# A change to a kernel

A Trainium2 kernel in Tile. Each change is traced through the code before it is run; then its result is given, and at the end why.

## The inputs

From the reference program:

~~~python
D_MODEL = 1024
BATCH = 1
SEQ = 128
DEPTH = 2
DEC_BATCH = 1
DEC_SEQ = 1024
PAST_LEN = 128
GRID_W = 64
HEAD_DIM = 64
BRANCH_WIDTH = D_MODEL // 2
A_HEADS = BRANCH_WIDTH // HEAD_DIM
A_KV_HEADS = A_HEADS // 4
A_GROUP = A_HEADS // A_KV_HEADS
B_GROUPS = 4
B_GROUP_WIDTH = BRANCH_WIDTH // B_GROUPS
POOL_WINDOWS = (2, 4, 8, 16)
C_HEADS = BRANCH_WIDTH // HEAD_DIM
C_WIDTH = C_HEADS * HEAD_DIM
NA_ROWS = 8
NA_COLS = 16
D_HEADS = 8
D_NOPE = 64
D_ROPE = 32
D_V = 64
D_WIDTH = D_HEADS * D_V
D_Q_LORA = 384
D_KV_LORA = 256
Q_BLOCK = 128
ROPE_THETA = 10000.0
EPS = 1e-6
N_EVEN = (DEPTH + 1) // 2
N_ODD = DEPTH // 2
EVEN_IN_SIZES = (A_HEADS * HEAD_DIM, A_KV_HEADS * HEAD_DIM, A_KV_HEADS * HEAD_DIM, BRANCH_WIDTH, BRANCH_WIDTH, BRANCH_WIDTH)
ODD_IN_SIZES = (C_WIDTH, C_WIDTH, C_WIDTH, C_WIDTH, D_Q_LORA, D_KV_LORA, D_ROPE, D_WIDTH)
EVEN_IN = sum(EVEN_IN_SIZES)
ODD_IN = sum(ODD_IN_SIZES)
kernel_name = 'hybrid_flow_prefix_trunk_step'
~~~

The reference program's inputs, by name, type and shape:

~~~text
x_prompt: float32 [1, 128, 1024]
x_sample: float32 [1, 1024, 1024]
cache_a_k: float32 [1, 1, 128, 2, 64]
cache_a_v: float32 [1, 1, 128, 2, 64]
cache_c_k: float32 [1, 1, 128, 8, 64]
cache_c_v: float32 [1, 1, 128, 8, 64]
cache_d_ckv: float32 [1, 1, 128, 256]
cache_d_kpe: float32 [1, 1, 128, 32]
c: float32 [1, 1024]
c_ctx: float32 [1024]
w_mod: float32 [2, 1024, 3072]
b_mod: float32 [2, 3072]
g_pre: float32 [2, 1024]
g_post: float32 [2, 1024]
w_in_e: float32 [1, 1024, 2304]
a_q_norm: float32 [1, 64]
a_k_norm: float32 [1, 64]
b_map: float32 [1, 4, 128, 128]
b_scale: float32 [1, 512]
w_out_e: float32 [1, 1024, 1024]
w_in_o: float32 [1, 1024, 3232]
c_rpb: float32 [1, 8, 15, 31]
d_q_norm: float32 [1, 384]
d_w_uq: float32 [1, 384, 768]
d_kv_norm: float32 [1, 256]
d_w_ukv: float32 [1, 256, 1024]
w_out_o: float32 [1, 1024, 1024]
~~~

## The kernel

This version passes the check below. Parts that the changes do not touch are left out, as marked.

~~~python
from contextlib import ExitStack
import concourse.bass as bass
import concourse.tile as tile
from concourse import mybir
F32 = mybir.dt.float32
F32R = mybir.dt.float32r
AF = mybir.ActivationFunctionType
ALU = mybir.AluOpType
AX = mybir.AxisListType
PSUM = bass.MemoryType.PSUM
DRAM = bass.MemoryType.DRAM
D = 1024
# ... lines 13 to 17 left out
def f32(ap):
    return ap.bitcast(F32)
def weave(main, fill, frac=1.0):
# ... lines 21 to 42 left out
class Kern:
    def __init__(self, nc, tc, I, O, es):
        self.nc, self.tc, self.I, self.O, self.es = nc, tc, I, O, es
# ... lines 46 to 48 left out
        self.ps = es.enter_context(tc.tile_pool(name="ps", bufs=1, space=PSUM))
        self.tmp = self.pnp = self.Gd = None
    def S(self, shape, dt=F32, name="s"):
        return self.slab.tile(shape, dt, tag="s", bufs=NS_SLAB, name=name)
    def W(self, shape, dt=F32, name="w"):
        return self.slab.tile(shape, dt, tag="w", bufs=NW_SLAB, name=name)
    def A(self, name="pa"):
        return self.ps.tile([128, 512], F32, tag="A", bufs=NA, name=name)
    def B(self, name="pb"):
        return self.ps.tile([128, 512], F32, tag="B", bufs=8 - NA, name=name)
    C = B
    def T(self, shape, dt=F32, tag="t", bufs=2):
        pool = self.pnp if self.pnp is not None and tag in ("hf", "xss", "xs2", "xd", "xr") else self.tmp
        return pool.tile(shape, dt, tag=tag, bufs=bufs, name=tag)
    def K(self, shape, dt=F32, name="k"):
        return self.cst.tile(shape, dt, tag=name, bufs=1, name=name)
# ... lines 65 to 70 left out
    def mm(self, out, l, r, st=True, sp=True):
        self.nc.tensor.matmul(out=out, lhsT=l, rhs=r, start=st, stop=sp)
# ... lines 73 to 76 left out
    def tr(self, out, in_):
        n = in_.shape[0]
        self.nc.tensor.transpose(out, in_, self.ident[0:n, 0:n])
    def dma(self, out, in_):
        self.nc.sync.dma_start(out=out, in_=in_)
    def acopy(self, out, in_, scale=None):
        if scale is None:
            self.nc.scalar.copy(out=out, in_=in_)
        else:
            self.nc.scalar.activation(out=out, in_=in_, func=AF.Copy, scale=scale)
    def vcopy(self, out, in_):
        self.nc.vector.tensor_copy(out=out, in_=in_)
    def vtt(self, out, a, b, op=ALU.mult):
        self.nc.vector.tensor_tensor(out=out, in0=a, in1=b, op=op)
    def ptt(self, out, a, b, op=ALU.mult):
        self.nc.gpsimd.tensor_tensor(out=out, in0=a, in1=b, op=op)
    def stt(self, out, a, s, b, op0=ALU.mult, op1=ALU.mult):
        self.nc.vector.scalar_tensor_tensor(out=out, in0=a, scalar=s, in1=b, op0=op0, op1=op1)
    def vts(self, out, a, s1, s2=None, op0=ALU.mult, op1=ALU.add):
        if s2 is None:
            self.nc.vector.tensor_scalar(out=out, in0=a, scalar1=s1, scalar2=None, op0=op0)
        else:
            self.nc.vector.tensor_scalar(out=out, in0=a, scalar1=s1, scalar2=s2, op0=op0, op1=op1)
# ... lines 100 to 106 left out
        nc, I = self.nc, self.I
# ... lines 108 to 114 left out
    def setup(self):
        nc, I = self.nc, self.I
        self.ident = self.K([128, 128], name="ident")
        self.dma(self.ident, I["k_ident"])
        self.gpre = self.K([128, 2, 8], name="gpre")
        self.dma(self.gpre, I["g_pre"].rearrange("l (k p) -> p l k", p=128))
        self.eps = self.K([128, 1], name="eps")
        nc.vector.memset(self.eps, EPS)
        self.ones = self.K([128, 32], name="ones")
        nc.vector.memset(self.ones, 1.0)
        self.sh = [self.K([128, 8, 2], name=f"sh{l}") for l in range(2)]
        self.sc = [self.K([128, 8, 2], name=f"sc{l}") for l in range(2)]
        self.ggrow = [self.K([128, 256], name=f"ggrow{l}") for l in range(2)]
        self.oneh = self.K([128, 2, 128], F32R, name="oneh")
    def setup2(self):
# ... lines 130 to 137 stand in the diff
        self.dma(dst, bass.AP(tensor=src.tensor, offset=src.offset, ap=[[n, 4], [0, 32], [1, n]]))
    def mod_block_load(self, kp):
        r = []
        for i in range(2):
            for h in range(2):
# ... lines 143 to 145 left out
                r.append(t)
        return r
    def mod_block(self, kp, wt):
        ps = self.C("modps")
# ... lines 150 to 156 left out
    def mod_block_end(self, kp, ps, mrow):
        self.tr(ps[:, 128:256], mrow)
        v = ps[:, 128:256].rearrange("p (j r) -> p j r", j=4)
        ks = slice(2 * kp, 2 * kp + 2)
# ... lines 161 to 163 left out
    def mod_ss(self, l):
        I = self.I
# ... lines 166 to 178 left out
        def fin():
            ps = box["ps"]
            bm = self.W([128, 512], name="bm")
            self.bcast_rows(bm, I["b_mod"][l], 512)
            mrow = self.W([128, 512], name="mrow")
            self.vtt(mrow, ps, bm, ALU.add)
            box["m"] = mrow
# ... lines 186 to 194 left out
        L = [(1, lambda: load(0))]
# ... lines 196 to 200 left out
    def mod_gate(self, l, al=None):
        I = self.I
        al = al or self.W
# ... lines 204 to 213 left out
        def fin():
            bm = al([128, 2, 256], name="bg")
            self.bcast_rows(bm[:, 0], I["b_mod"][l, 2048:3072], 256)
            self.bcast_rows(bm[:, 1], I["g_post"][l], 256)
            self.vtt(self.ggrow[l], box["ps"][:, 0:256], bm[:, 0], ALU.add)
            self.vtt(self.ggrow[l], self.ggrow[l], bm[:, 1])
        L = [(1, lambda: load(0))]
# ... lines 221 to 239 left out
    def prenorm_k(self, l, g, k, xn, hi, lo, veng=False):
# ... lines 241 to 243 left out
        hf = self.T([128, 384], tag="hf")
# ... lines 245 to 294 left out
        C = [slice(512 * n, 512 * n + 512) for n in range(2)]
# ... lines 296 to 308 left out
        def fin():
            s2 = box["s2"]
            ss = self.T([128, 1], tag="xss")
            self.vtt(ss, s2[:, 0:1], s2[:, 1:2], ALU.add)
            r = self.rstd(ss, D, [128, 1], "x")
            for n in range(2):
                self.stt(x[:, C[n]], box["y"][1][:, n], r, x[:, C[n]], ALU.mult, ALU.add)
                store(x[:, C[n]], C[n])
        L = []
# ... lines 318 to 328 left out
        def p1():
            s2 = box["s2"]
            ss = self.T([128, 1], tag="xss")
            self.vtt(ss, s2[:, 0:1], s2[:, 1:2], ALU.add)
            box["r"] = self.rstd(ss, D, [128, 1], "x")
        def p2():
            y, x = box["y"], box["x"]
            for n in range(2):
                self.stt(y[:, n], box["a"][n], box["r"], gg[:, n])
                c = slice(512 * n, 512 * n + 512)
                self.vtt(x[:, c], x[:, c], y[:, n], ALU.add)
            put(x, y.rearrange("p a b -> p (a b)"))
        return [(1, p0), (1, p1), (1, p2)]
class Chunk:
    def __init__(self, kn, src, n, kt=8, alloc="w", veng=False):
        self.veng = veng
        self.kn, self.src, self.n, self.kt = kn, src, n, kt
        self.al = kn.W if alloc == "w" else kn.S
# ... lines 347 to 349 left out
    def load1(self, i, al=None):
# ... lines 351 to 361 left out
    def load(self, al=None):
# ... lines 363 to 371 left out
class Stream:
    def __init__(self, chunks):
        self.c, self.nl, self.ns = chunks, 0, 0
    def need(self, i):
        while self.ns <= min(i, len(self.c) - 1):
            self._load(self.ns)
            self.c[self.ns].split()
            self.ns += 1
# ... lines 380 to 396 left out
    t1 = kn.T([128, nt, nh, 64], tag="t1")
# ... lines 398 to 410 left out
def layer0(kn):
    nc, I, O = kn.nc, kn.I, kn.O
# ... lines 413 to 415 left out
    p1 = kn.open_tmp("t0")
# ... lines 417 to 422 left out
        kn.xnorm(xn[t], kn.W([128, 1024], name="sqx"), xn[t])
# ... lines 424 to 428 left out
    kn.bm0 = kn.W([128, 4, 128], name="bm0")
# ... lines 430 to 490 left out
    wl = Stream([Chunk(kn, w_in[:, 0:256], 256, veng=True), Chunk(kn, w_in[:, 256:512], 256, veng=True)])
# ... lines 492 to 522 left out
    for c, w in rt.values():
        for i in range(2):
            kn.ptt(c[:, i], cs[:, i], w[:, i, None, :].to_broadcast([128, 8, 64]))
    wl.need(0)
    wl._load(1)
    kvg(6, range(9))
    kvg(7, range(9))
    p1.__exit__(None, None, None)
# ... lines 531 to 544 stand in the diff
        k = kn.T([128, 4, 2, 64], tag="k", bufs=3)
        kb[i] = k
        if i < 2:
# ... lines 548 to 556 left out
    def kv2(i):
        k = kb[i]
        c, w = rt["k"]
        if i < 2:
            rope_tok(kn, k, 4, 2, c[:, 0, 4 * i:4 * i + 4], c[:, 1, 4 * i:4 * i + 4], [k])
        else:
            kn.ptt(k[:, 0], k[:, 0], w[:, 0, None, :].to_broadcast([128, 2, 64]))
            kn.dma(O[2][0, 0], k[:, 0])
# ... lines 565 to 593 stand in the diff
        q = kn.T([128, 2, 4, 64], tag="q")[:, 0:nt]
        heads_rms(kn, ps.rearrange("p (t h d) -> p t h d", h=4, d=64), q, (nt, 4))
        outs = [Qs[2 * c + i][:, t:t + nt, :].rearrange("p t (h d) -> p t h d", h=2) for i in range(2)]
        if t < 8:
            rope_tok(kn, q, nt, 4, rt["q"][0][:, 0, t:t + nt], rt["q"][0][:, 1, t:t + nt], outs)
        else:
            for i in range(2):
                kn.ptt(outs[i][:, 0], q[:, 0, 2 * i:2 * i + 2], w[:, 0, None, :].to_broadcast([128, 2, 64]))
    def q_main(c):
        L = []
        for t0 in range(0, 9, 2):
            nt = min(2, 9 - t0)
            box = {}
            def g(t, k0, k1, t0=t0, nt=nt, box=box):
# ... lines 608 to 611 left out
                for k in range(k0, k1):
                    kn.mm3(box["b"][:, 256 * t:256 * t + 256], hTh[k][:, x], hTl[k][:, x], ch.hi(k), ch.lo(k), k == 0, k == 7)
                if k1 == 8 and t == nt - 1:
                    q_evac(c, t0, nt, box["b"])
            for t in range(nt):
                for k0, k1 in ((0, 3), (3, 6), (6, 8)):
                    L.append((330 * (k1 - k0), lambda t=t, k0=k0, k1=k1, g=g: g(t, k0, k1)))
        return L
    def q_alloc(c):
        for i in range(2):
            Qs[2 * c + i] = kn.S([128, 9, 128], name=f"Q{2 * c + i}")
    gl = []
    for g in range(4):
        gl += [("u", g, 1280 + 128 * g), ("gb", g, 1792 + 128 * g)]
# ... lines 626 to 635 stand in the diff
    q_alloc(1)
    fill = mods[2:]
    fill = fill[:4] + [(1, lambda: gs._load(0))] + fill[4:]
    fill.insert(-5, (1, lambda: gs.need(0)))
    weave(q_main(1), fill, 0.9)
    p1.__exit__(None, None, None)
    p2 = kn.open_tmp("t0b")
    kn.oTs = [dict(), dict()]
# ... lines 644 to 647 left out
    kn.vcopy(bmh, bmr)
    kn.vtt(bml, bmr, f32(bmh), ALU.subtract)
# ... lines 650 to 653 left out
    kn.dma(icn, bass.AP(tensor=src.tensor, offset=src.offset, ap=[[0, 128], [1, 64]]))
    kn.oTp = kn.W([128, 8, 128], name="oTp")
    def ch_main(i, evac):
        L = []
# ... lines 658 to 671 left out
    def pool_mixer(g, u, up, put):
        w = 2 << g
        box = {}
        def chain(src, n):
            cur, lo, hi = src, 0, n + 16
            for s in range(g + 1):
# ... lines 678 to 682 left out
                lo, hi, cur = a, b, nxt
# ... lines 684 to 716 left out
    units = [UnitA(kn, p, hf, Qs, KH, KL, V) for p in range(4) for hf in range(2)]
    for i, (kind, g, _) in enumerate(gl):
        fill = [(1, lambda i=i: gs.ahead(i))]
# ... lines 720 to 744 left out
            a, b = (0, 8) if i == 8 else (8, nm)
            fill += mods0[a:b]
        if i == 10:
# ... lines 748 to 754 stand in the diff
        f()
# ... lines 756 to 761 stand in the diff
        self.last = p == 3 and hf == 1
        self.early = False
    def mpiece(self, h, t, c):
        kn = self.kn
        if h == 0 and t == 0 and c == 0:
            self.mx = kn.K1([128, 2, 4, 3], name="mx0") if self.early else kn.T([128, 2, 4, 3], tag="mx")
        b = kn.B("mp")[:, 0:384]
        kn.mm(b, self.mlhs(h, t), self.mrhs(h, 384 * c, 384 * c + 384))
# ... lines 770 to 787 stand in the diff
        hts = [(h, t) for h in range(2) for t in range(4)]
        for h, t, c in [(h, t, c) for c in range(3) for h, t in hts] if early else [(h, t, c) for h, t in hts for c in range(3)]:
            L.append((self.mc, lambda h=h, t=t, c=c: self.mpiece(h, t, c)))
        return L + [(300, self.mprep)], [(220, lambda: self.mrows(0)), (220, lambda: self.mrows(1))]
    def scores(self, kt, h):
        kn = self.kn
        a = kn.A("st")
        ps = self.spasses(kt, h)
# ... lines 796 to 802 stand in the diff
            return
        if kt == 1:
            self.acc = kn.W([128, 2, 512], name="acc")
# ... lines 806 to 818 stand in the diff
        kn = self.kn
        R = ColSums(kn)
        def f0():
            g = self.gT()
            kn.vtt(g, g, self.pv)
        return [(1, f0), (440, lambda: R.sums(lambda h, c: self.acc[:, h, 256 * c:256 * c + 256])), (1, R.split),
                (1, lambda: None), (440, lambda: R.spread(self.gT()))]
class ColSums:
    def __init__(self, kn):
        self.kn = kn
    def sums(self, src):
        kn = self.kn
# ... lines 831 to 837 left out
    def half(self, i):
        c = slice(128 * i, 128 * i + 128)
        self.kn.nc.vector.reciprocal(out=self.R[:, c], in_=self.b[:, c])
    def split(self):
        kn = self.kn
# ... lines 843 to 845 left out
        kn.vtt(hl[:, 1], self.R, f32(hl[:, 0]), ALU.subtract)
    def spread(self, g):
        kn, hl = self.kn, self.hl
        b = kn.B("rb")
        for c in range(2):
# ... lines 851 to 856 stand in the diff
        fill, rows = units[i + 1].maxima() if i + 1 < len(units) else ([], [])
        other = (extra or {}).pop(i, [])
        if two and i + 2 < len(units):
            other = other + units[i + 2].prep()
        if not two and i + 1 < len(units):
            fill = ([] if i + 1 in skip else units[i + 1].prep() + [(4000, lambda: None)]) + merge(fill, other, 5)
        else:
            fill = merge(fill, other, 0) if fill else other
        main = []
        for kt in range(u.nkt):
            for h in range(2):
                main.append((220 * u.npass, lambda u=u, kt=kt, h=h: u.scores(kt, h)))
            if kt < 2 and tail:
                main.append(tail.pop(0))
            elif tail:
                main.append(tail.pop(0))
# ... lines 873 to 885 stand in the diff
        self.kv = p // 2
        self.Q, self.KH, self.KL, self.V = Qs[p], KH[self.kv], KL[self.kv], V
    def prep(self, alloc=None):
# ... lines 889 to 961 stand in the diff
    def s5():
        pv = kn.B("pvp")
        for p in range(4):
            for h in range(2):
                kv = p // 2
                kn.mm(pv[64 * h:64 * h + 64, 128 * p:128 * p + 128], Vp[:, 64 * kv:64 * kv + 64], X["P"][:, 2 * p + h])
        g = kn.oTp[:, 0:4, :]
        kn.vtt(g, g, v4(pv))
        Pv = X["P"].rearrange("p (c i h) q -> p c h i q", c=2, h=2)
        X["R"] = ColSums(kn)
# ... lines 972 to 979 stand in the diff
    def __init__(self, kn, l):
        self.kn, self.l, self.t = kn, l, {}
    def make(self, g, k, xn):
        if k not in self.t:
            self.t[k] = [self.kn.S([128, 1152], F32R, name=f"hT1{s}{k}") for s in "hl"]
        self.kn.prenorm_k(self.l, g, k, xn, self.hi(k, g), self.lo(k, g))
    def hi(self, k, g, a=0, b=384):
        return self.t[k][0][:, 384 * g + a:384 * g + b]
    def lo(self, k, g, a=0, b=384):
        return self.t[k][1][:, 384 * g + a:384 * g + b]
def outproj(kn, l, xsrc, put, store, ocs=None, last=None):
    box = [dict() for _ in range(9)]
# ... lines 992 to 1008 left out
    def run(wo, fills):
        for t in range(9):
# ... lines 1011 to 1023 left out
            if t == 8 and last:
                main, fin = kn.out_last(box[8], wo, (4, 5, 6, 7, 0, 1, 2, 3), gg[1], last)
                weave(main, pa + [(1, lambda: store(7, box[7]["x"]))], 0.9)
                return [(1, fin)]
# ... lines 1028 to 1030 left out
def attention_A(kn, units, Qs, KHp, KLp, Vp):
    I = kn.I
    kn.pn = kn.tc.tile_pool(name="pn", bufs=1)
    kn.pnp = kn.pn.__enter__()
    p3 = kn.open_tmp("t1")
    wo = Chunk(kn, I["w_out_e"][0], 1024, 8, "s")
    L = prompt_A(kn, Qs, KHp, KLp, Vp)
    side = {}
# ... lines 1039 to 1047 stand in the diff
    H = HT(kn, 1)
    xn = [None] * 9
    def put(t, x, y):
# ... lines 1051 to 1053 left out
    tail = run_units(kn, units, side, extra={0: kn.mod_gate(1, kn.S), 7: [(18000, lambda: None)] + pre})
    pg = lambda g, ks: [(350, lambda g=g, k=k: H.make(g, k, xn[3 * g:3 * g + 3])) for k in ks]
    mix = lambda ks: [a for k in ks for g in range(2) for a in pg(g, (k,))]
# ... lines 1057 to 1071 left out
    kn.cmask = kn.T([128, 64], tag="cmask", bufs=1)
    kn.dma(kn.cmask, I["k_cmask"])
    oc, tail, gd = layer1(kn, H, st, last + pg(2, range(8)))
# ... lines 1075 to 1077 left out
    L, tail, wo = layer1_latent(kn, H, gd, st, tail, pre, oc)
    tail = tail[:-1] + [(4000, lambda: None), tail[-1], (2000, lambda: None)] + L.prompt_norm()
    tail.insert(-1, (2000, lambda: None))
    for _, f in run(wo, {0: tail}):
# ... lines 1082 to 1086 left out
        self.kn, self.H, self.st, self.i = kn, H, st, i
    def atoms(self, evac, gs=(0, 1, 2)):
        kn, H = self.kn, self.H
        L = []
# ... lines 1091 to 1107 left out
        self.KL = [kn.S([128, 1152], F32R, name="cKL") for _ in range(2)]
        self.KLp = [kn.T([128, 128], F32R, tag=f"cKLp{h}", bufs=1) for h in range(2)]
# ... lines 1110 to 1119 left out
class NeighborPair:
    def __init__(self, kn, p, oc, sh):
        self.kn, self.p, self.oc, self.sh = kn, p, oc, sh
        self.KL, self.KLp = sh.KL, sh.KLp
# ... lines 1124 to 1126 left out
        kn, nc = self.kn, self.kn.nc
# ... lines 1128 to 1130 left out
        T = self.tab[h, part] = kn.W([128, 64 * n + 128], name="EZ"[part])
# ... lines 1132 to 1135 left out
        kn, nc = self.kn, self.kn.nc
        n = (14, 9)[part]
        T = self.tab[h, part]
# ... lines 1139 to 1144 left out
    def k_split(self, b, n, KH, KL, pool=False):
        kn = self.kn
        rs = [slice(64 * h, 64 * h + 64) for h in range(2)]
# ... lines 1148 to 1157 left out
        kn, p = self.kn, self.p
# ... lines 1159 to 1161 left out
        kn = self.kn
        self.KH = [kn.S([128, 1152], F32R, name="cKH") for _ in range(2)]
        self.KHp = [kn.T([128, 128], F32R, tag=f"cKHp{h}", bufs=1) for h in range(2)]
# ... lines 1165 to 1168 left out
        kn, p = self.kn, self.p
# ... lines 1170 to 1177 left out
        kn, p = self.kn, self.p
# ... lines 1179 to 1184 left out
        kn, p = self.kn, self.p
# ... lines 1186 to 1189 left out
        kn = self.kn
# ... lines 1191 to 1193 left out
        kn, p = self.kn, self.p
# ... lines 1195 to 1203 left out
        self.QP = [self.kn.S([128, 1152], F32R, name="cQP") for _ in range(2)]
    def q_evac(self, g, b):
        kn = self.kn
        c = slice(384 * g, 384 * g + 384)
        rs = [slice(64 * h, 64 * h + 64) for h in range(2)]
# ... lines 1209 to 1215 left out
        kn = self.kn
# ... lines 1217 to 1221 left out
        kn = self.kn
# ... lines 1223 to 1225 left out
        L = []
# ... lines 1227 to 1236 left out
        kn, nc = self.kn, self.kn.nc
        q = slice(128 * t, 128 * t + 128)
        QP, KH, KL = self.QP[h], self.KH[h], self.KL[h]
        mx = kn.T([128, 2], tag="cmx", bufs=4)
# ... lines 1241 to 1256 left out
        T = self.tab[h, 0 if edge else 1]
# ... lines 1258 to 1270 left out
        tiles = [(0, 128, 0)] + [(128 + 128 * i, 128, 1 + row0 // 2 + i) for i in range(4)]
# ... lines 1272 to 1275 left out
        kn = self.kn
# ... lines 1277 to 1290 left out
        kn = self.kn
# ... lines 1292 to 1295 left out
        for i, (_, _, vt) in enumerate(tiles):
# ... lines 1297 to 1299 left out
    def norm(self, hf):
        kn, nc, p = self.kn, self.kn.nc, self.p
        n = 4 if hf < 2 else 1
        g = self.G[:, 512 * hf:512 * hf + 512] if hf < 2 else kn.oTp[:, p, :]
        pv, sm = self.pv, self.sms[hf]
# ... lines 1305 to 1321 left out
    def attend(self, lag=2):
        kn = self.kn
        seq = [(t, h) for t in range(9) for h in range(2)]
        st, pts, L = {}, {}, []
# ... lines 1326 to 1333 left out
        def tr(n):
            pts[n] = self.st2(*st[n])
        def pv(n):
# ... lines 1337 to 1358 left out
def layer1(kn, H, st, fill0):
    oc = kn.dram.tile([9, 128, 8, 128], F32, name="oc")
    kn.oTp = kn.W([128, 8, 128], name="oTp1")
# ... lines 1362 to 1365 left out
    def pre(L, i, a=4, b=8):
# ... lines 1367 to 1374 left out
        L = proj(0).atoms(n.k_evac, (g,))
# ... lines 1376 to 1389 left out
    kn.Gd = [None] * 4
# ... lines 1391 to 1400 left out
    for p in range(4):
# ... lines 1402 to 1404 left out
        main, tail = n.attend()
# ... lines 1406 to 1416 left out
        fill = last_k + A + [(1, m.q_start)] + pre(proj(c + 1).atoms(m.q_evac), c + 1)
# ... lines 1418 to 1420 left out
        fill = merge(tab[0], tail) + [(1, m.silu)] + tab[1]
        V = pre(m.v_atoms(proj(c + 2)), c + 2)
        K = proj(c + 3).atoms(m.k_evac, (0, 1))
        K = [(1, m.k_start)] + K[:3] + [(1, lambda: st.need(c + 4))] + K[3:6] + [(1, lambda: st._load(c + 5))] + K[6:]
        weave(V + K, fill, 0.6)
        last_k = proj(c + 3).atoms(m.k_evac, (2,))
        for _ in range(2):
            last_k.pop(0)[1]()
class UnitD(Unit):
    npass = 3
    mc = 250
    def __init__(self, kn, p, hf, L):
        super().__init__(kn, p, hf, 4 + p, 96 ** -0.5)
        self.L = L
    def prep(self):
# ... lines 1436 to 1442 stand in the diff
    def fin(self):
        def put():
            t = slice(4 * self.hf, 4 * self.hf + 4)
            self.kn.dma(self.L.oc[t, :, 4 + self.p, :].rearrange("t p q -> p t q"), self.gT().rearrange("p (t q) -> p t q", q=128))
        return super().fin() + ([(1, put)] if self.p < 3 else [])
    def mlhs(self, h, t):
        return self.QH[0:96, h, 128 * t:128 * t + 128]
# ... lines 1450 to 1460 stand in the diff
    def __init__(self, kn, H):
        self.kn, self.H = kn, H
        self.kpe = kn.K1([128, 10, 32], name="kpe")
# ... lines 1464 to 1466 left out
        self.K = [{}, {}]
        self.V = [None, None]
        self.vp, self.vt = None, {}
    def setup(self):
        kn, nc, I = self.kn, self.kn.nc, self.kn.I
        qkw = kn.S([128, 640], name="qkw")
# ... lines 1473 to 1481 left out
    def alloc_K1(self, i):
# ... lines 1483 to 1486 left out
        d, c = self.K[1][x, (i - 1) % 2], self.K[0][x, 0]
        if i == 1 or i == 2:
            self.kn.nc.gpsimd.tensor_copy(out=d[64:96, :], in_=f32(c[64:96, :]))
        else:
            self.kn.acopy(d[64:96, :], f32(c[64:96, :]))
    def alloc_K(self, s, eng=None):
# ... lines 1493 to 1500 stand in the diff
        b = kn.B("kpT")
        for i in range(n):
            kn.tr(b[0:32, 128 * i:128 * i + 128], self.kpe[:, i0 + i, :])
        m = min(n, 9 - i0)
        c = slice(128 * i0, 128 * (i0 + m))
        if m > 0:
            kn.acopy(h0[64:96, c], b[0:32, 0:128 * m])
            kn.vtt(l0[64:96, c], b[0:32, 0:128 * m], f32(h0[64:96, c]), ALU.subtract)
        if m < n:
            kn.acopy(self.kpp[64:96, 0, :], b[0:32, 128 * m:128 * n])
            kn.vtt(self.kpp[64:96, 1, :], b[0:32, 128 * m:128 * n], f32(self.kpp[64:96, 0, :]), ALU.subtract)
    def kpe_copy(self, a, b):
        kn, K = self.kn, self.K[0]
# ... lines 1514 to 1522 left out
        kn = self.kn
# ... lines 1524 to 1530 left out
    def tok(self, t, ca, cb):
        kn, nc, O, H = self.kn, self.kn.nc, self.kn.O, self.H
# ... lines 1533 to 1542 left out
        def evac():
            a, b = box["a"]
            jk = box["q"] = kn.T([128, 384], tag="cqn", bufs=3)
            s1 = kn.T([128, 2], tag="s1")
            s2 = kn.T([128, 1], tag="s2")
# ... lines 1548 to 1581 left out
        main = [(840, lambda c0=c0, ch=ch, k0=k0: gemm(c0, ch, k0)) for c0, ch in ((0, ca), (1, cb)) for k0 in (0, 2, 4, 6)]
        return main, [(1000, lambda: None), (220, lambda: self.put_ckv(box["k"], 128 + 128 * t)), (330, tq)]
    def load_uk(self, p):
        kn, I = self.kn, self.kn.I
# ... lines 1586 to 1591 left out
    def load_uq(self, p, al=None):
        kn, I = self.kn, self.kn.I
# ... lines 1594 to 1597 left out
    def split_uk(self, p, al=None):
        kn = self.kn
# ... lines 1600 to 1606 left out
    def split_uq(self, p, al=None):
        kn = self.kn
        al = al or kn.W
        r = self.raw
        rv = r.rearrange("p k h c -> p (k h) c")
        for x in range(2):
            d = rv[:, :, 96:128].rearrange("p m (a x f) -> p m a x f", a=2, x=2)[:, :, :, x, :]
            s = rv[:, :, 64:96].rearrange("p m (a x f) -> p m a x f", a=2, x=2)[:, :, :, 1 - x, :]
            kn.vcopy(d, s)
        h_ = al([128, 3, 2, 128], F32R, name="uqh")
        l_ = al([128, 3, 2, 128], F32R, name="uql")
        kn.acopy(h_, r)
        kn.vtt(l_, r, f32(h_), ALU.subtract)
        self.w["q", p] = (h_, l_)
    def kstep(self, p, c0, n):
        kn = self.kn
        K = self.K[p % 2]
        hl = self.w["k", p]
        b = kn.B("dk")[:, 0:n]
# ... lines 1626 to 1634 stand in the diff
            lo = [self.Kp[:, 1, h, :] for h in range(2)]
        else:
            hi = [K["h", h][:, c0:c0 + n] for h in range(2)]
            lo = [K["l", h][:, c0:c0 + n] for h in range(2)]
        for h in range(2):
            kn.acopy(hi[h][0:64], b[64 * h:64 * h + 64])
        for h in range(2):
            kn.vtt(lo[h][0:64], b[64 * h:64 * h + 64], f32(hi[h][0:64]), ALU.subtract)
    def vstep(self, p, i):
        kn = self.kn
        hl = self.w["k", p]
        if self.vp != p:
            self.vp, self.V[p % 2] = p, kn.S([128, 9, 128], name="dV")
# ... lines 1648 to 1656 left out
        kn = self.kn
# ... lines 1658 to 1670 left out
        L = []
# ... lines 1672 to 1674 left out
    def q_gemm(self, p, h, hf, QH, QL):
        kn = self.kn
        wh, wl = self.w["q", p]
# ... lines 1678 to 1683 left out
        t1 = kn.T([128, 512], tag="dt1", bufs=1)
        kn.vtt(t1[64:128], b[64:128], self.rt[64:128, c])
        kn.vtt(t1[64:96], t1[64:96], t1[96:128], ALU.add)
        kn.nc.gpsimd.tensor_copy(out=QH[64:96, h], in_=t1[64:96])
        kn.ptt(QL[64:96, h], t1[64:96], f32(QH[64:96, h]), ALU.subtract)
    def prompt(self, p):
        kn, nc = self.kn, self.kn.nc
        X = {}
        v2 = lambda b: b[:, 0:256].rearrange("p (h q) -> p h q", h=2)
        def s0():
            wh, wl = self.w["q", p]
            b = kn.B("dqp")
            for h in range(2):
                for k in range(3):
                    kn.mm3(b[:, 128 * h:128 * h + 128], wh[:, k, h, :], wl[:, k, h, :], self.cqT(k, 0, 1024, 128),
                           self.cqT(k, 1, 1024, 128), k == 0, k == 2)
            X["K"], X["V"], Q = self.Kp, self.Vp, self.KQ[:, 2:4]
            X["Q"] = Q
            bv = v2(b)[0:96]
            kn.acopy(Q[0:96, 0], bv)
            kn.vtt(Q[0:96, 1], bv, f32(Q[0:96, 0]), ALU.subtract)
        def s1():
# ... lines 1706 to 1727 stand in the diff
        def s4():
            P, V = X["P"], X["V"]
            b = kn.B("dsum")
            for h in range(2):
                kn.mm(b[32 * h:32 * h + 32, 0:128], kn.ones, P[:, h])
# ... lines 1733 to 1736 left out
            pv = kn.B("dpvp")
            for h in range(2):
                kn.mm(pv[64 * h:64 * h + 64, 0:128], V[:, 64 * h:64 * h + 64], P[:, h])
# ... lines 1740 to 1747 left out
def layer1_latent(kn, H, gd, st, tail, pre, oc):
    nc, I, tc = kn.nc, kn.I, kn.tc
# ... lines 1750 to 1757 left out
    kn.pnp = None
# ... lines 1759 to 1763 left out
        kn.Gd[p] = None
    def load_gd(p):
        kn.Gd[p] = kn.W([128, 1024], name="gd")
        kn.dma(kn.Gd[p], gdr[p - 1])
    kn.pc = tc.tile_pool(name="l1c", bufs=1)
    kn.cst1 = kn.pc.__enter__()
    L = Latent(kn, H)
    L.oc = oc
    units = [UnitD(kn, p, hf, L) for p in range(4) for hf in range(2)]
# ... lines 1773 to 1776 left out
    al, L0 = kn.S, kn.W
    def load_rt():
        L.rt = kn.S([128, 1024], name="rtT")
        kn.dma(L.rt[64:128, :], I["k_ropet"])
    m, rows = units[0].maxima(True)
    for t in range(9):
        main, tr = L.tok(t, ca, cb)
        fill = []
# ... lines 1785 to 1811 left out
        for _, g in f:
# ... lines 1813 to 1817 left out
    L.psum = kn.T([128, 256], tag="psum", bufs=1)
# ... lines 1819 to 1828 left out
    for _, f in P1[:2] + rows:
        f()
    side, extra = {(0, 1): post0}, {7: [(18000, lambda: None)] + pre}
# ... lines 1832 to 1845 left out
    for i in range(8):
        u, kt = 6 + i // 4, 2 * (i % 4)
        side.setdefault((u, kt), []).append((1, lambda i=i: wo.load1(i)))
        side.setdefault((u, kt + 2), []).append((1, lambda i=i: wo.split1(i)))
    tail = run_units(kn, units, side, extra=extra, two=False, skip=(1,), frac=0.85)
    return L, tail, wo
def body(nc, tc, I, O):
    with ExitStack() as es:
        with tc.manual_schedule():
            kn = Kern(nc, tc, I, O, es)
            units, Qs, KHp, KLp, Vp = layer0(kn)
# ... lines 1857 to 1906 left out
    arrays, I = {}, {}
# ... lines 1908 to 1910 left out
        I[name] = nc.dram_tensor(f"in_{name}", a.shape, mybir.dt.from_np(a.dtype), kind="ExternalInput").ap()
# ... lines 1912 to 1916 left out
~~~

## The check

Each version is built for the chip and then run in the instruction-level simulator with its race detector on. The run must end, and the outputs must be finite and agree with the reference within bounds. A version can fail by a data race, a semaphore race, a deadlock, NaN or inf, wrong values, a read of memory that it has not written, or a refusal by the build. The simulator fills memory that was never written with NaN and refuses most reads of bytes that still belong to an earlier tile. Tile gives a tile its slot at its first write; tiles of one tag take their slots in the order in which the code first writes them, while other ready work may be reordered; a deadlock over slots is found when the kernel is built.

## Change 1, to the kernel above

~~~diff
--- before.py
+++ after.py
@@ -130,8 +130,8 @@
         oh = self.W([128, 2, 128], name="oh0")
         self.dma(oh, self.I["k_oneh"])
         self.vcopy(self.oneh, oh)
-        self.identr = self.K([128, 128], F32R, name="identr")
-        self.vcopy(self.identr, self.ident)
+        self.negid = self.K([128, 128], F32R, name="negid")
+        self.vts(self.negid, self.ident, -1.0)
     def sil(self, k):
         return self.silrep[:, k].rearrange("p a s -> p (a s)")
     def bcast_rows(self, dst, src, n):
@@ -531,14 +531,14 @@
     p1 = kn.open_tmp("t0a")
     kn.setup2()
     KH = [kn.S([128, 1152], F32R, name=f"KH{i}") for i in range(2)]
-    KL = [kn.S([66, 1152], F32R, name=f"KL{i}") for i in range(2)]
+    KL = [kn.S([65, 1152], F32R, name=f"KL{i}") for i in range(2)]
     V = kn.S([128, 9, 128], name="V")
     KHp = kn.K([128, 2, 128], F32R, name="KHp")
-    KLp = kn.K([66, 2, 128], F32R, name="KLp")
+    KLp = kn.K([65, 2, 128], F32R, name="KLp")
     Vp = kn.K([128, 128], name="Vp")
     for i in range(2):
-        nc.gpsimd.memset(f32(KL[i][64:66, :]), 1.0)
-    nc.gpsimd.memset(f32(KLp[64:66]), 1.0)
+        nc.gpsimd.memset(f32(KL[i][64:65, :]), 1.0)
+    nc.gpsimd.memset(f32(KLp[64:65]), 1.0)
     kn.dma(V[:, 0, :], I["cache_a_v"][0, 0].rearrange("p h d -> p (h d)"))
     kb = {}
     def kv1(i):
@@ -565,29 +565,24 @@
             kn.acopy(k[:, 1], nw[:, 2])
     def kv3(i):
         k, n = kb[i], 4 if i < 2 else 2
-        kh = kn.W([128, 4, 2, 2, 64], F32R, name="kh")
-        for v in range(2):
-            kn.acopy(kh[:, 0:n, v], k[:, 0:n, v, None, :].to_broadcast([128, n, 2, 64]))
-        kl = kn.W([128, 4, 2, 64], F32R, name="kl")
-        kn.vtt(kl[:, 0:n], k[:, 0:n], f32(kh[:, 0:n, :, 0, :]), ALU.subtract)
-        kb[i] = (kh, kl)
-    def kv4(i, v):
-        kh, kl = kb[i]
         b = kn.C("kT").rearrange("p (i q) -> p i q", i=4)
-        n = 4 if i < 2 else 2
         for t in range(n):
-            kn.tr(b[:, t], (f32(kh[:, t, v]) if v < 2 else f32(kl[:, t])).rearrange("p a d -> p (a d)"))
+            kn.tr(b[:, t], k[:, t].rearrange("p h d -> p (h d)"))
         if i < 2:
             put = [(slice(128 + 512 * i, 640 + 512 * i), slice(0, 4))]
         else:
             put = [(None, slice(0, 1)), (slice(0, 128), slice(1, 2))]
         for c, ts in put:
             bv = b[:, ts].rearrange("p t q -> p (t q)")
-            if v < 2:
-                kn.acopy(KHp[:, v] if c is None else KH[v][:, c], bv)
-            else:
-                for y in range(2):
-                    kn.vcopy(KLp[0:64, y] if c is None else KL[y][0:64, c], bv[64 * y:64 * y + 64])
+            hi = [KHp[:, v] if c is None else KH[v][:, c] for v in range(2)]
+            lo = [KLp[0:64, v] if c is None else KL[v][0:64, c] for v in range(2)]
+            rs = [slice(64 * v, 64 * v + 64) for v in range(2)]
+            for v in range(2):
+                kn.acopy(hi[v][rs[v]], bv[rs[v]])
+            for v in range(2):
+                kn.vtt(lo[v], bv[rs[v]], f32(hi[v][rs[v]]), ALU.subtract)
+            for v in range(2):
+                kn.acopy(hi[v][rs[1 - v]], bv[rs[v]])
     Qs = {}
     def q_evac(c, t, nt, ps):
         w = rt["q"][1]
@@ -626,10 +621,8 @@
     gl += [("ga", g, 768 + 128 * g) for g in range(4)]
     gs = Stream([Chunk(kn, w_in[:, c:c + 128], 128, veng=True) for _, _, c in gl])
     fill = [(1, lambda: kv1(0)), (500, lambda: kv1(2)), (500, lambda: kv1(1)), (800, lambda: kv2(0)), (800, lambda: kv2(2)),
-            (800, lambda: kv2(1)), (500, lambda: kv3(0)), (500, lambda: kv3(2)), (500, lambda: kv4(0, 0)),
-            (800, lambda: kv3(1)), (1, lambda: None)]
-    fill += [(500, lambda i=i, v=v: kv4(i, v)) for i, v in ((0, 1), (0, 2), (2, 0), (2, 1), (2, 2), (1, 0), (1, 1), (1, 2))]
-    fill.insert(-3, (500, lambda: wl.need(1)))
+            (800, lambda: kv2(1)), (500, lambda: None), (500, lambda: kv3(0)), (500, lambda: kv3(2)),
+            (500, lambda: None), (500, lambda: kv3(1)), (500, lambda: wl.need(1)), (1500, lambda: None)]
     mods = kn.mod_ss(1)
     q_alloc(0)
     weave(q_main(0), merge(fill, mods[:2], 6), 1.0)
@@ -748,7 +741,7 @@
             fill += units[0].prep(kn.W)
         if i == 11:
             f, rows = units[0].maxima()
-            fill += f + units[1].prep()[:1]
+            fill += f
         weave(ch_main(i, evac), fill, 0.9)
     p2.__exit__(None, None, None)
     for _, f in rows:
@@ -756,6 +749,7 @@
     return units, Qs, KHp, KLp, Vp
 class Unit:
     nkt = 9
+    wide = False
     def __init__(self, kn, p, hf, j, scale):
         self.kn, self.p, self.hf, self.j, self.scale = kn, p, hf, j, scale
         self.P = {}
@@ -770,18 +764,14 @@
         kn.nc.vector.tensor_reduce(out=self.mx[:, h, t, c:c + 1], in_=b, axis=AX.X, op=ALU.max)
     def mprep(self):
         kn = self.kn
-        m = kn.T([128, 2, 4], tag="m8")
-        kn.nc.vector.tensor_reduce(out=m, in_=self.mx, axis=AX.X, op=ALU.max)
-        ms = kn.T([128, 2, 4, 2], F32R, tag="ms")
-        kn.vts(ms[:, :, :, 0], m, -1.0)
-        kn.stt(ms[:, :, :, 1], m, -1.0, f32(ms[:, :, :, 0]), ALU.mult, ALU.subtract)
-        self.ms = ms
+        self.ms = kn.T([128, 2, 4], F32R, tag="ms")
+        kn.nc.vector.tensor_reduce(out=self.ms, in_=self.mx, axis=AX.X, op=ALU.max)
     def mrows(self, h):
         kn = self.kn
         b = kn.B("mT")
         for t in range(4):
-            kn.mm(b[0:2, 128 * t:128 * t + 128], self.ms[:, h, t, :], kn.identr)
-        kn.acopy(self.mdst(h), b[0:2])
+            kn.mm(b[0:1, 128 * t:128 * t + 128], self.ms[:, h, t:t + 1], kn.negid)
+        kn.acopy(self.mdst(h), b[0:1])
     def maxima(self, early=False):
         L = []
         self.early = early
@@ -796,7 +786,7 @@
         for i, (l, r) in enumerate(ps):
             kn.mm(a, l, r, i == 0, i == len(ps) - 1)
         if h == 0:
-            self.P[kt] = kn.W([128, 2, 512], name="P")
+            self.P[kt] = kn.T([128, 2, 512], tag="Px") if self.wide and kt in (4, 5) else kn.W([128, 2, 512], name="P")
         P = self.P[kt]
         kn.nc.scalar.activation(out=P[:, h], in_=a, func=AF.Exp, scale=self.scale)
         if h == 0:
@@ -806,13 +796,14 @@
             (kn.vtt if self.last else kn.ptt)(self.acc, self.P[0], P, ALU.add)
         elif kt > 1:
             (kn.vtt if self.last else kn.ptt)(self.acc, self.acc, P, ALU.add)
-    def pvs(self, kt):
-        kn = self.kn
-        if kt == 0:
-            self.pv = kn.C("pv")
-        P = self.P.pop(kt)
-        for h in range(2):
-            kn.mm(self.pv[64 * h:64 * h + 64, :], self.vst(kt, h), P[:, h, :], kt == 0, kt == self.nkt - 1)
+    def pvs(self, *kts):
+        kn = self.kn
+        for kt in kts:
+            if kt == 0:
+                self.pv = kn.C("pv")
+            P = self.P.pop(kt)
+            for h in range(2):
+                kn.mm(self.pv[64 * h:64 * h + 64, :], self.vst(kt, h), P[:, h, :], kt == 0, kt == self.nkt - 1)
     def gT(self):
         return self.kn.oT(self.j, 512 * self.hf, 512 * self.hf + 512)
     def fin(self):
@@ -851,6 +842,7 @@
             for x in range(2):
                 kn.mm(b[:, 256 * c:256 * c + 256], kn.oneh[:, c, :], hl[:, x], x == 0, x == 1)
         kn.vtt(g, g, b)
+PV_GROUPS = {3: (0, 1), 5: (2, 3), 8: (4, 5, 6)}
 def run_units(kn, units, side, frac=0.82, extra=None, two=True, skip=()):
     tail = []
     for i, u in enumerate(units):
@@ -873,13 +865,23 @@
             main += side.get((i, kt), [])
             if kt == u.nkt - 1:
                 main += rows
-            if kt >= 2:
-                main.append((860, lambda u=u, kt=kt: u.pvs(kt - 2)))
+            if kt in PV_GROUPS:
+                ks = PV_GROUPS[kt]
+                main.append((860 * len(ks), lambda u=u, ks=ks: u.pvs(*ks)))
         weave(main, fill, frac)
-        tail = [(860, lambda u=u: u.pvs(u.nkt - 2)), (860, lambda u=u: u.pvs(u.nkt - 1)), *u.fin()]
+        tail = [(1720, lambda u=u: u.pvs(7, 8)), (1, lambda: None), *u.fin()]
     return tail
+def split_heads(kn, b, QP, QM):
+    rs = [slice(64 * h, 64 * h + 64) for h in range(2)]
+    for h in range(2):
+        kn.acopy(QP[h][rs[h]], b[rs[h]])
+    for h in range(2):
+        kn.vtt(QP[h][rs[1 - h]], b[rs[h]], f32(QP[h][rs[h]]), ALU.subtract)
+    for h in range(2):
+        kn.acopy(QM[h], b[rs[h]])
 class UnitA(Unit):
     npass = 2
+    wide = True
     mc = 200
     def __init__(self, kn, p, hf, Qs, KH, KL, V):
         super().__init__(kn, p, hf, p, 64 ** -0.5)
@@ -889,73 +891,52 @@
         al = alloc or self.kn.S
         def p0():
             kn = self.kn
-            q = self.Q[:, 4 * self.hf:4 * self.hf + 4, :].rearrange("p t (h d) -> p t h d", h=2)
-            self.qs = kn.W([128, 4, 2, 2, 64], F32R, name="qs")
-            kn.acopy(self.qs[:, :, :, 0, :], q)
-            kn.vtt(self.qs[:, :, :, 1, :], q, f32(self.qs[:, :, :, 0, :]), ALU.subtract)
-        def p1(h):
-            kn = self.kn
             b = kn.B("qT")
             for t in range(4):
-                kn.tr(b[:, 128 * t:128 * t + 128], f32(self.qs[:, t, h]).rearrange("p a d -> p (a d)"))
-            if h == 0:
-                self.QP = al([128, 2, 512], F32R, name="QP")
-                self.QM = al([66, 2, 512], F32R, name="QM")
-            kn.acopy(self.QP[:, h], b)
-        def p2():
-            self.kn.acopy(self.QM[0:64], f32(self.QP[0:64]))
-        return [(1, p0), (900, lambda: None), (440, lambda: p1(0)), (440, lambda: p1(1)), (400, p2)]
+                kn.tr(b[:, 128 * t:128 * t + 128], self.Q[:, 4 * self.hf + t, :])
+            self.QP = al([128, 2, 512], F32R, name="QP")
+            self.QM = al([65, 2, 512], F32R, name="QM")
+            split_heads(kn, b, [self.QP[:, h] for h in range(2)], [self.QM[0:64, h] for h in range(2)])
+        return [(440, p0), (800, lambda: None)]
     def mlhs(self, h, t):
         return self.QP[:, h, 128 * t:128 * t + 128]
     def mrhs(self, h, a, b):
         return self.KH[:, a:b]
     def mdst(self, h):
-        return self.QM[64:66, h]
+        return self.QM[64:65, h]
     def spasses(self, kt, h):
         c = slice(128 * kt, 128 * kt + 128)
-        return [(self.KH[:, c], self.QP[:, h, :]), (self.KL[0:66, c], self.QM[0:66, h, :])]
+        return [(self.KH[:, c], self.QP[:, h, :]), (self.KL[0:65, c], self.QM[0:65, h, :])]
     def vst(self, kt, h):
         return self.V[:, kt, 64 * self.kv:64 * self.kv + 64]
 def prompt_A(kn, Qs, KHp, KLp, Vp):
     nc = kn.nc
     X = {}
     v4 = lambda b: b.rearrange("p (h q) -> p h q", q=128)
-    def s0():
-        qs = X["qs"] = kn.S([128, 8, 2, 64], F32R, name="qsp")
+    def s1():
+        X["QP"] = kn.S([128, 8, 128], F32R, name="QPp")
+        X["QM"] = kn.S([65, 8, 128], F32R, name="QMp")
+        X["ms"] = kn.T([128, 8], F32R, tag="msp", bufs=1)
+        b = v4(kn.B("qTp"))
         for p in range(4):
-            q = Qs[p][:, 8, :].rearrange("p (h d) -> p h d", h=2)
-            kn.acopy(qs[:, 2 * p:2 * p + 2, 0, :], q)
-            kn.vtt(qs[:, 2 * p:2 * p + 2, 1, :], q, f32(qs[:, 2 * p:2 * p + 2, 0, :]), ALU.subtract)
-    def s1(i):
-        if i == 0:
-            X["QP"] = kn.S([128, 8, 128], F32R, name="QPp")
-            X["QM"] = kn.S([66, 8, 128], F32R, name="QMp")
-            X["m"] = kn.T([128, 8], tag="mp8", bufs=1)
-        b = v4(kn.B("qTp"))
-        for h in range(4):
-            kn.tr(b[:, h], f32(X["qs"][:, 4 * i + h]).rearrange("p a d -> p (a d)"))
-        hs = slice(4 * i, 4 * i + 4)
-        kn.acopy(X["QP"][:, hs], b)
-        kn.vcopy(X["QM"][0:64, hs], f32(X["QP"][0:64, hs]))
+            kn.tr(b[:, p], Qs[p][:, 8, :])
+        QP, QM = (X[x].rearrange("p (a h) q -> p a h q", h=2) for x in ("QP", "QM"))
+        split_heads(kn, b, [QP[:, :, h] for h in range(2)], [QM[0:64, :, h] for h in range(2)])
     def s2(i):
         b = v4(kn.B("mpp"))
         for h in range(4):
             kn.mm(b[:, h], X["QP"][:, 4 * i + h], KHp[:, i])
-        nc.vector.tensor_reduce(out=X["m"][:, 4 * i:4 * i + 4], in_=b, axis=AX.X, op=ALU.max)
-        if i == 1:
-            ms = X["ms"] = kn.T([128, 8, 2], F32R, tag="msp", bufs=1)
-            kn.vts(ms[:, :, 0], X["m"], -1.0)
-            kn.stt(ms[:, :, 1], X["m"], -1.0, f32(ms[:, :, 0]), ALU.mult, ALU.subtract)
+        nc.vector.tensor_reduce(out=X["ms"][:, 4 * i:4 * i + 4], in_=b, axis=AX.X, op=ALU.max)
     def s3(i):
         b = v4(kn.B("mTp"))
         for h in range(4):
-            kn.mm(b[0:2, h], X["ms"][:, 4 * i + h], kn.identr)
-        kn.acopy(X["QM"][64:66, 4 * i:4 * i + 4], b[0:2])
+            kn.mm(b[0:1, h], X["ms"][:, 4 * i + h:4 * i + h + 1], kn.negid)
+        kn.acopy(X["QM"][64:65, 4 * i:4 * i + 4], b[0:1])
     def s4(i):
         b = v4(kn.B("sp"))
         for h in range(4):
             kn.mm(b[:, h], KHp[:, i], X["QP"][:, 4 * i + h], True, False)
-            kn.mm(b[:, h], KLp[0:66, i], X["QM"][0:66, 4 * i + h], False, True)
+            kn.mm(b[:, h], KLp[0:65, i], X["QM"][0:65, 4 * i + h], False, True)
         if i == 0:
             X["P"] = kn.S([128, 8, 128], name="Pp")
         nc.scalar.activation(out=X["P"][:, 4 * i:4 * i + 4], in_=b, func=AF.Exp, scale=64 ** -0.5)
@@ -972,8 +953,8 @@
         X["R"].sums(lambda h, c: Pv[:, c, h])
     def s7():
         X["R"].spread(kn.oTp[:, 0:4, :].rearrange("p j q -> p (j q)"))
-    L = [(1, s0)]
-    for c, f in ((440, s1), (220, s2), (220, s3), (440, s4)):
+    L = [(440, s1)]
+    for c, f in ((220, s2), (220, s3), (440, s4)):
         L += [(c, lambda f=f, i=i: f(i)) for i in range(2)]
     return L + [(600, s5), (1, lambda: X["R"].split()), (440, s7)]
 class HT:
@@ -1039,9 +1020,10 @@
     for i, (u, kt) in enumerate(((0, 2), (1, 2), (2, 2), (5, 2), (6, 2), (6, 5), (7, 0), (7, 3))):
         side.setdefault((u, kt), []).append((1, lambda i=i: wo.load1(i)))
         side.setdefault((u, kt + 3), []).append((1, lambda i=i: wo.split1(i)))
-    for i, a in enumerate(L):
-        side.setdefault((3 + i // 6, 2 + i % 6), []).append(a)
-    for _, f in units[1].prep()[1:]:
+    at = [(3, kt) for kt in range(2, 9)] + [(4, 7), (4, 8), (5, 1)]
+    for u, a in zip(at, L):
+        side.setdefault(u, []).append(a)
+    for _, f in units[1].prep():
         f()
     x1 = kn.dram.tile([1152, 1024], F32, name="x1")
     xin = lambda t: I["x_sample"][0][128 * t:128 * t + 128, :] if t < 8 else I["x_prompt"][0]
@@ -1436,7 +1418,7 @@
         L = self.L
         def f(h):
             if h == 0:
-                self.QH = self.kn.S([98, 2, 512], F32R, name="QH")
+                self.QH = self.kn.S([97, 2, 512], F32R, name="QH")
                 self.QL = self.kn.W([96, 2, 512], F32R, name="QL")
             L.q_gemm(self.p, h, self.hf, self.QH, self.QL)
         return [(300, lambda h=h: f(h)) for h in range(2)]
@@ -1450,11 +1432,11 @@
     def mrhs(self, h, a, b):
         return self.L.K[self.p % 2]["h", h][0:96, a:b]
     def mdst(self, h):
-        return self.QH[96:98, h]
+        return self.QH[96:97, h]
     def spasses(self, kt, h):
         c = slice(128 * kt, 128 * kt + 128)
         Kh, Kl = self.L.K[self.p % 2]["h", h], self.L.K[self.p % 2]["l", h]
-        return [(Kh[0:96, c], self.QH[0:96, h, :]), (Kl[0:98, c], self.QH[0:98, h, :]), (Kh[0:96, c], self.QL[0:96, h, :])]
+        return [(Kh[0:96, c], self.QH[0:96, h, :]), (Kl[0:97, c], self.QH[0:97, h, :]), (Kh[0:96, c], self.QL[0:96, h, :])]
     def vst(self, kt, h):
         return self.L.V[self.p % 2][:, kt, 64 * h:64 * h + 64]
 class Latent:
@@ -1493,8 +1475,8 @@
         kn, nc = self.kn, self.kn.nc
         for h in range(2):
             self.K[s]["h", h] = kn.S([96, 1152], F32R, name=f"dKh{s}{h}")
-            self.K[s]["l", h] = kn.S([98, 1152], F32R, name=f"dKl{s}{h}")
-            (eng or nc.vector).memset(f32(self.K[s]["l", h][96:98, :]), 1.0)
+            self.K[s]["l", h] = kn.S([97, 1152], F32R, name=f"dKl{s}{h}")
+            (eng or nc.vector).memset(f32(self.K[s]["l", h][96:97, :]), 1.0)
     def kpe_rows(self, i0, n):
         kn = self.kn
         h0, l0 = self.K[0]["h", 0], self.K[0]["l", 0]
@@ -1626,9 +1608,9 @@
         for k in range(2):
             kn.mm3(b, hl[:, 0, k, 0], hl[:, 1, k, 0], self.ckT(k, 0, c0, n), self.ckT(k, 1, c0, n), k == 0, k == 1)
         if c0 >= 1152:
-            self.KQ = kn.W([98, 4, 2, 128], F32R, name="dKQ")
+            self.KQ = kn.W([97, 4, 2, 128], F32R, name="dKQ")
             self.Kp = self.KQ[:, 0:2]
-            kn.nc.vector.memset(f32(self.Kp[96:98]), 1.0)
+            kn.nc.vector.memset(f32(self.Kp[96:97]), 1.0)
             for h in range(2):
                 kn.vcopy(self.Kp[64:96, :, h, :], f32(self.kpp[64:96]))
             hi = [self.Kp[:, 0, h, :] for h in range(2)]
@@ -1706,22 +1688,19 @@
             b = v2(kn.B("dmp"))
             for h in range(2):
                 kn.mm(b[:, h], X["Q"][0:96, 0, h], X["K"][0:96, 0, h])
-            m = kn.T([128, 2], tag="dm2")
-            nc.vector.tensor_reduce(out=m, in_=b, axis=AX.X, op=ALU.max)
-            ms = X["ms"] = kn.T([128, 2, 2], F32R, tag="dms")
-            kn.vts(ms[:, :, 0], m, -1.0)
-            kn.stt(ms[:, :, 1], m, -1.0, f32(ms[:, :, 0]), ALU.mult, ALU.subtract)
+            X["ms"] = kn.T([128, 2], F32R, tag="dms")
+            nc.vector.tensor_reduce(out=X["ms"], in_=b, axis=AX.X, op=ALU.max)
         def s2():
             b = v2(kn.B("dmT"))
             for h in range(2):
-                kn.mm(b[0:2, h], X["ms"][:, h], kn.identr)
-            kn.acopy(X["Q"][96:98, 0], b[0:2])
+                kn.mm(b[0:1, h], X["ms"][:, h:h + 1], kn.negid)
+            kn.acopy(X["Q"][96:97, 0], b[0:1])
         def s3():
             b = v2(kn.B("dsp"))
             K, Q = X["K"], X["Q"]
             for h in range(2):
                 kn.mm(b[:, h], K[0:96, 0, h], Q[0:96, 0, h], True, False)
-                kn.mm(b[:, h], K[0:98, 1, h], Q[0:98, 0, h], False, False)
+                kn.mm(b[:, h], K[0:97, 1, h], Q[0:97, 0, h], False, False)
                 kn.mm(b[:, h], K[0:96, 0, h], Q[0:96, 1, h], False, True)
             P = X["P"] = kn.T([128, 2, 128], tag="dPp", bufs=1)
             nc.scalar.activation(out=P, in_=b, func=AF.Exp, scale=96 ** -0.5)
~~~

### Trace

1. The hunks in order.
- setup2: identr becomes negid, same shape and F32R, written by `vts(..., -1.0)`.
- layer0: KL and KLp go from 66 to 65 partitions, and the ones row is 64:65.
- kv3/kv4 merge: tiles kh and kl (tag w) go; PSUM "kT" is split into KH/KHp and KL/KLp.
- fill list: eight kv4 atoms go; `wl.need(1)` is near the end.
- unit 1's prep leaves block 11.
- Unit: ms is one column, mrows uses one row, P may use tag "Px", and pvs takes several kt.
- run_units: PV_GROUPS and a new tail; split_heads is added.
- UnitA: prep transposes Q directly, QM has 65 rows.
- prompt_A: s0 goes, s1 is single. attention_A gets a new `at` list.
- UnitD, alloc_K, kstep and Latent.prompt: 98 becomes 97.

2. kv3 operands. `kn.tr(b[:, t], k[:, t].rearrange("p h d -> p (h d)"))` puts head v on PSUM partitions 64v to 64v+63. For i=0, n=4 and c=128:640, so bv is [128,512]. For v=1: `acopy(hi[1][64:128], bv[64:128])`, then `vtt(lo[1], bv[64:128], f32(hi[1][64:128]), subtract)` into KL[1][0:64], then `acopy(hi[1][0:64], bv[64:128])`. KH[1] holds the high part in both halves, as the copied pairs did before. The vtt has one PSUM input and one SBUF input, which satisfies the skill page "PSUM — Partial Sum Buffer": at most one tensor input from PSUM.
For i=2, n=2: ts 0:1 goes to KHp and KLp, ts 1:2 to columns 0:128. i=1 covers 640:1152. All 1152 columns are written.

3. Is k still valid at kv3? Tag "k" has bufs=3, and kv1 makes exactly three tiles (i=0,2,1). kv1 and kv2 of each i precede its kv3 in fill. `kb[i] = k` is now read by kv3 under the same name, since the overwrite `kb[i] = (kh, kl)` is gone. For i=2, k[:,0] is scaled in kv2 and k[:,1] is filled by `kn.acopy(k[:, 1], nw[:, 2])`. Both are complete before the transposes, by tracked dependencies.

4. wl.need(1) sits before the last blank atom of the first weave; q_main(1) runs in the next weave and reads ch.hi of chunk 1. The weave ends first, and the split precedes the use. The W tiles it takes now compete with six fewer kh/kl tiles.

5. Score algebra in UnitA. split_heads, h=0: QP[0] rows 0:64 = qh, rows 64:128 = ql. h=1: rows 64:128 = qh, rows 0:64 = ql. KH has kh in both halves, so pass one gives kh·qh + kh·ql whichever half holds which. QM[0:64] = qh with KL = kl gives kl·qh. Row 64: ones times the negative max. All the key-query products of the old form are present.
The source b[rs[h]] comes from Q[:, 4hf+t, :] with layout (h d): `outs` rearranges Qs as "p t (h d)". The heads match.

6. The max rounded once to F32R: does it change values? The row is one number per query, added to every key, while sums and PV use the same P. A shift common to all keys cancels in the division, and the rounding moves the exponent's argument by a small fraction only. In mrows, out b[0:1] = ms[:,h,t:t+1].T @ negid = -max per query; the -1 diagonal is exact. The copy lands at QM[64:65] from partition 0; starts 64 and 96 are on quadrant boundaries.
`tensor_reduce(out=self.ms, in_=self.mx, axis=AX.X, op=ALU.max)`: [128,2,4,3] to [128,2,4]. A max selects and does not accumulate, so a low-precision accumulation check has no sum to object to; the output is a 4-byte dtype. The Trainium skill does not say how the builder treats an F32R reduce output, so a little risk remains.
The matmul of one stationary column in F32R: no rule against it is stated either. It is the other small build risk.

7. Are all the ones and extra rows written? KL 64:65, KLp 64:65, dKl 96:97 and Kp 96:97 are memset. QM row 64 by mrows, QMp row 64 by s3(0) and s3(1), QH row 96 by mrows, KQ's Q row 96 by s2. Passes read 0:65 and 0:97 on both operands. No row without a writer.

8. PV_GROUPS by hand. kt=3: pvs(0,1); kt=5: pvs(2,3); kt=8: pvs(4,5,6); tail: pvs(7,8). Each kt from 0 to 8 appears once; start is kt 0 and stop is kt 8. P.pop follows the scores of that kt. acc's first add uses self.P[0] at kt=1, before the pop at kt=3. The two h groups lie on different quadrants, so one h's start clears nothing of the other's.

9. Slots under the grouping. UnitA: at kt=3 four P tiles are held in W (0 to 3), where formerly three were (kt-2 to kt). kt 4 and 5 go to Px with bufs=2, freed by pvs(4,5,6) at kt=8; the next unit's Px write comes at its kt=4, later. At kt=8 W holds 6,7,8. Each unit's prep no longer takes a W tile qs, so the extra P replaces it roughly one for one.
UnitD: wide is False, so W holds 4 to 8, five tiles, two more than before. If an exp at kt=8 waited for a slot freed only by pvs(4,5,6), which follows scores(8,1) on TensorE, progress would hang on free A banks. NW_SLAB and NA are in left-out lines; this cannot be closed or confirmed. It is the main place for a deadlock.

10. Px memory: 2 x 2*512*4 = 8192 bytes per partition in pool t1. The t1 total cannot be formed, and the slabs are unchanged. A space refusal is possible but no printed line shows one.

11. Tail order. New tail: pvs(7,8), blank, then fin's five: seven entries, as before. The next unit's kt=0 pops pvs(7,8) after its scores; f0 reads self.pv two pops later. The order is correct.

12. prompt_A. L now has s1, s2 x2, s3 x2, s4 x2, s5, split, s7: ten. `at` has 7+2+1 = ten, so zip drops nothing. s4(1) falls at (3,8), s5 at (4,7), split (4,8), s7 (5,1). Unit 3's ColSums is finished in unit 4's early atoms, and unit 4's sums come after the third pop in unit 5, so the objects do not cross. S tiles: QPp, QMp and Pp without qsp, one fewer. QP viewed "p (a h) q -> p a h q" gives [64,4,128] per head, matching b[rs[h]] of v4; head 2a+h agrees with s2 and s4's index 4i+h.

13. Unit 1's prep now runs wholly in attention_A before run_units. Unit 0's rows use ms after p2's exit, in the same place as before, with open_tmp("t1") coming later. `units[1].prep()` has two atoms, both run. QP and QM use S in both forms.

14. Leftover uses: printed code has no remaining kn.identr, kv4 or qs reader. Latent.prompt's ms [128,2] sliced h:h+1 fits b[0:1,h].

15. Weighing. Values, rows and ordering close. The riskiest new access is the longer-held P in UnitD's W slots (step 9), followed by t1 space and the F32R reduce. For UnitA, `self.P[kt] = kn.T(...tag="Px")` closes the slot count; for UnitD no printed line shows a fault. The forecast is a pass, with deadlock as the leading alternative.

Verdict before the run: it passes the check (chance of passing: 71 in 100).

### Result

The version passed the check. It also gave the right result on a Trainium2 chip.

## Why change 1 passed

A near version deadlocked:

~~~text
DeadlockException: Deadlock detected!
Tile srow_4267 (needed by I-4268, InstReciprocal from kernel.py::831) is waiting for a slot of tag 'srow' (without tag= or offset=, a tile's tag is its name) of pool 't1' (bufs=1); all of that tag's slots are held by srow_4247.
Tile mp_4280 (needed by I-4281, InstMatmult from kernel.py::72) is waiting for a slot of tag 'B' of pool 'ps' (bufs=5); all of that tag's slots are held by mp_4269, mp_4277, pv_4272, sum_4242, sum_4262.
If the tiles on a line above must be live at the same time, raise bufs= for their tag or give some of them another tag.
  line 1891, in kernel: with tile.TileContext(nc) as tc:
~~~

From that version to this one:

~~~diff
--- before.py
+++ after.py
@@ -1021,6 +1021,7 @@
         side.setdefault((u, kt), []).append((1, lambda i=i: wo.load1(i)))
         side.setdefault((u, kt + 3), []).append((1, lambda i=i: wo.split1(i)))
-    for i, a in enumerate(L):
-        side.setdefault((3 + i // 6, 2 + i % 6), []).append(a)
+    at = [(3, kt) for kt in range(2, 9)] + [(4, 7), (4, 8), (5, 1)]
+    for u, a in zip(at, L):
+        side.setdefault(u, []).append(a)
     for _, f in units[1].prep():
         f()
~~~

The easiest break was the prompt's column sums overlapping those of another unit. `run_units` pops one tail entry per kt, so in unit 4 unit 3's entries fall as follows: `pvs(7, 8)` at kt 0, blank at 1, `f0` at 2, `R.sums` at 3, `R.split` at 4, blank at 5, `R.spread` at 6. The line `at = [(3, kt) for kt in range(2, 9)] + [(4, 7), (4, 8), (5, 1)]` puts s5 at (4, 7), after that split and spread. The prompt's split at (4, 8) and `s7` at (5, 1) come before unit 4's own `R.sums` at unit 5's kt 3.

The near version placed the ten atoms by `(3 + i // 6, 2 + i % 6)`. Entry 7, s5, falls at (4, 3), directly after unit 3's sums and before its split. The message fits: tag 'srow' has bufs=1 and is held by srow_4247, while srow_4267 is needed by I-4268, an InstReciprocal. Likely the held slot can be freed only by the first split, queued behind that reciprocal on VectorE. Two sum tiles then stay in tag 'B', so mp_4280 finds all five slots taken. The rule, one live srow, comes from the message. The kernel before change 1 had twelve atoms, so s5 was entry 9 at (4, 5), after the split.

The trace in hindsight. The forecast was right. Step 12 decided it: ten atoms in ten places and no crossing ColSums. It did not name the one-slot srow behind that need. Its "Unit 3's ColSums is finished in unit 4's early atoms" is false: the spread is the seventh pop, at kt 6 of 0 to 8. Step 1's "eight kv4 atoms go" is false: nine go, `kv4(0, 0)` and the eight in the added list. The pass settles the doubts in steps 6, 9 and 10 for this build: the F32R reduce output, UnitD's five P tiles in tag w, and t1 space. Step 9 rested on the left-out NW_SLAB and NA. The chip run gave the right result too.

To carry over. When a change shortens a list of atoms placed by index beside another unit's tail, recompute the slot of each atom and check that tiles of a one-slot tag, here srow, are released before the next user writes.
